# A change to a kernel

A Trainium2 kernel in raw Bass. Each change is traced through the code before it is run; then its result is given, and at the end why.

## The inputs

From the reference program:

~~~python
D_MODEL = 1024
BATCH = 1
SEQ = 512
DEPTH = 1
EPS = 1e-6
CHUNK = 128
SSD_INNER = D_MODEL
SSD_HEADDIM = 64
SSD_HEADS = SSD_INNER // SSD_HEADDIM
SSD_GROUPS = 2
SSD_STATE = 128
SSD_CONV = 4
SSD_CONV_DIM = SSD_INNER + 2 * SSD_GROUPS * SSD_STATE
LRU_WIDTH = D_MODEL
LRU_BLOCKS = 4
LRU_BLOCK = LRU_WIDTH // LRU_BLOCKS
LRU_CONV = 4
LRU_C = 8.0
RET_HEADS = 4
RET_QK_DIM = D_MODEL // (2 * RET_HEADS)
RET_V_DIM = D_MODEL // RET_HEADS
RET_WIDTH = RET_HEADS * RET_V_DIM
ROPE_BASE = 10000.0
FFN_DIM = 3 * D_MODEL
FFN_CONV = 3
N_BRANCHES = 3
IN_SPLITS = (SSD_INNER, SSD_CONV_DIM, SSD_HEADS, LRU_WIDTH, LRU_WIDTH,
             RET_HEADS * RET_QK_DIM, RET_HEADS * RET_QK_DIM, RET_WIDTH, RET_WIDTH,
             N_BRANCHES * D_MODEL)
IN_PROJ_DIM = sum(IN_SPLITS)
DEPTH_2 = 2
N_A_LAYERS = DEPTH_2 // 2
N_B_LAYERS = DEPTH_2 - N_A_LAYERS
D_FF = 2816
FFN_HALF = 0.5
MEM_TOKENS = 256
MEM_HEADS = 4
MEM_HEAD_DIM = 64
MEM_WIDTH = MEM_HEADS * MEM_HEAD_DIM
def setup_inputs(seed=0):
    out = dict(first_inputs(seed))
    for name, value in second_inputs(seed + 1).items():
        if name != "x":
            out[name + "_2"] = value
    return out
def setup_inputs(seed=0):
    import zlib
    import numpy as np
    out = dict(_drawn_inputs(seed))
    spreads = {}
    factors = {'ssd_conv_b': 2.708,
     'ssd_norm': 3.94,
     'lru_b_a': 8.0,
     'lru_b_i': 8.0,
     'norm_ffn': 2.726,
     'ffn_conv_b': 3.8,
     'mem_norm_g_2': 8.0,
     'g_mem_q_2': 8.0,
     'g_mem_k_2': 8.0,
     'g_q_lora_2': 8.0,
     'g_q_nope_2': 8.0,
     'g_q_rope_2': 8.0,
     'kv_norm_g_2': 8.0,
     'g_ckv_2': 8.0,
     'g_k_nope_2': 8.0,
     'g_k_rope_2': 8.0}
    for name, (base, spread) in spreads.items():
        noise = np.random.default_rng([zlib.crc32(name.encode()), seed]).standard_normal(out[name].shape)
        drawn = base * np.exp(spread * noise) if base else spread * noise
        out[name] = __import__('jax').numpy.asarray(drawn.astype(out[name].dtype))
    for name, factor in factors.items():
        out[name] = (out[name] * factor).astype(out[name].dtype)
    return out
~~~

## The kernel

This version passes the check below. Parts that the changes do not touch are left out, as marked.

~~~python
from contextlib import ExitStack
import numpy as np
import concourse.bass as bass
from concourse import mybir
F32 = mybir.dt.float32
F32R = mybir.dt.float32r
I32 = mybir.dt.int32
ALU = mybir.AluOpType
ACT = mybir.ActivationFunctionType
AX = mybir.AxisListType
P = 128
S = 512
D = 1024
DT = D // P
CH = S // P
EPS = 1e-6
KB = 8
# ... lines 18 to 21 left out
XBC = 12
LRU_BLOCKS, LRU_C = 4, 8.0
RET_HEADS, RET_DK = 4, 128
# ... lines 25 to 30 left out
WIDTH = [S - P * c for c in range(CH)]
BANK_CHUNKS = [(5, (0,)), (6, (1, 3)), (7, (2,))]
OFF = [0, WIDTH[0], WIDTH[0] + WIDTH[1] + WIDTH[3], WIDTH[0] + WIDTH[1]]
CAUSAL = sum(WIDTH)
# ... lines 35 to 41 stand in the diff
    ("s0b_in", 44, 44, 22), ("s0b_out", 24, 8, 8),
    ("s1a_in0", 8, 8, 4), ("ckv", 3, 3, 0), ("s1a_in", 36, 36, 18), ("s1a_out", 24, 8, 8),
    ("mla_in", 5, 5, 0), ("mem1", 4, 4, 2), ("mem1_pv", 0, 2, 2), ("ukv", 3, 12, 0), ("uq", 5, 9, 0),
    ("mla_pv", 0, 6, 6), ("wo1", 8, 8, 8),
    ("s1b_in", 44, 44, 22), ("s1b_out", 24, 8, 8),
# ... lines 47 to 56 left out
ST, PANELS = schedule()
# ... lines 58 to 68 left out
def at(c, i, step):
    return c if i is None else i * step + c
def pick(buf, c, i, step):
    if i is None:
        return buf[:, c]
    return buf[:, bass.ds(i * step + c, 1)].rearrange("p a n -> p (a n)")
def col(vec, c, i, step):
    return vec[:, c:c + 1] if i is None else vec[:, bass.ds(i * step + c, 1)]
class Steps:
    def __init__(self, sem):
        self.sem, self.n, self.reg = sem, 0, None
    def up(self, ins):
        ins.then_inc(self.sem, 1)
# ... lines 82 to 89 left out
def build(nc, A, out):
    with ExitStack() as ctx:
        def sb(stack, name, shape, dt=F32):
            return stack.enter_context(nc.sbuf_tensor(name, shape, dt))
        def sem(name):
            return ctx.enter_context(nc.semaphore(name))
# ... lines 96 to 98 left out
        h_hi = sb(ctx, "h_hi", [P, DT, S], F32R)
        h_lo = sb(ctx, "h_lo", [P, DT, S], F32R)
        x = sb(ctx, "x", [P, DT, S])
        stage = sb(ctx, "stage", [P, 2, S])
# ... lines 103 to 105 left out
        rstd = sb(ctx, "rstd", [P, S])
# ... lines 107 to 110 left out
        small = sb(ctx, "small", [P, 164])
        mat = {name: mats[:, j] for j, name in enumerate(MATS)}
        with ExitStack() as one:
# ... lines 114 to 117 left out
            with ExitStack() as r1:
                xbc = sb(r1, "xbc", [P, XBC, S])
                cb = sb(r1, "cb", [P, SSD_GROUPS, CAUSAL])
                decay = sb(r1, "decay", [P, 2, CAUSAL])
                dt_rows = sb(r1, "dt_rows", [SSD_HEADS, 2, S])
            with ExitStack() as r1:
                qk = sb(r1, "qk", [P, DT, S])
                v_tok = sb(r1, "v_tok", [P, CH, D])
                sgl = sb(r1, "sgl", [P, DT, S])
            with ExitStack() as r1:
                mg_hi = sb(r1, "mg_hi", [P, DT, S], F32R)
                mg_lo = sb(r1, "mg_lo", [P, DT, S], F32R)
                x_in = sb(r1, "x_in", [P, DT, S])
            r1 = one.enter_context(ExitStack())
            sb(r1, "region1", [P, 3 * DT, S])
            with ExitStack() as r2:
                br_hi = sb(r2, "br_hi", [P, DT, S], F32R)
                br_lo = sb(r2, "br_lo", [P, DT, S], F32R)
                with ExitStack() as r3:
                    sg = sb(r3, "sg", [P, DT, S])
                with ExitStack() as r3:
                    scores = sb(r3, "ret_scores", [P, 2, CAUSAL])
# ... lines 140 to 147 left out
            spare = sb(one, "spare", [P, 2, S])
# ... lines 149 to 178 left out
        ps = ctx.enter_context(nc.psum_tensor("ps", [P, 8, S], F32))
# ... lines 180 to 188 left out
        drained = sem("drained")
        posted = sem("posted")
        conv_done = sem("conv_done")
# ... lines 192 to 207 left out
        act_done = sem("act_done")
        acs_ready = sem("acs_ready")
        bcast_done = sem("bcast_done")
        decay_done = sem("decay_done")
# ... lines 212 to 227 left out
        eps_col = small[:, 160:161]
        whole = [(5, 0), (6, 0), (7, 0), (6, WIDTH[1])]
        def bank(t):
            return ps[:, t % BANKS]
# ... lines 232 to 238 stand in the diff
            tail = int(ST[name].n + ST[name].panels == PANELS)
            loops = times - head - tail
            if peel:
                body(None, 0)
            if loops == 1:
                body(None, head)
            else:
                with eng.Fori(0, loops) as i:
                    if steps:
                        steps[0].enter(i, steps[1])
                    body(i, head)
                if steps:
                    steps[0].leave(loops)
            if tail:
                body(None, times - 1)
# ... lines 254 to 272 left out
        def _(pool):
            done = ST["br0"].s + 8
            pool.wait_ge(posted, done)
            pool.dma_start(rope_r[:], A["rope_r"]).then_inc(side_loaded, 16)
            pool.wait_ge(side_loaded, 16)
            pool.dma_start(tmp[:], A["ret_decay"]).then_inc(side_loaded, 16)
            pool.wait_ge(side_loaded, 32)
            pool.wait_ge(posted, ST["ret_y"].s + 8)
            pool.dma_start(x_in[:], A["x"]).then_inc(side_loaded, 16)
            pool.wait_ge(side_loaded, 48)
            pool.wait_ge(posted, ST["s0a_out"].s + 8)
            pool.dma_start(mem_x[:], A["mem"]).then_inc(side_loaded, 16)
            pool.wait_ge(side_loaded, 64)
            pool.wait_ge(posted, ST["s1a_out"].s + 8)
# ... lines 287 to 290 left out
            for t in range(DT):
                pool.wait_ge(posted, last.s + t + 1)
# ... lines 293 to 295 left out
        def _(pe):
# ... lines 297 to 299 left out
            squares = [0]
# ... lines 301 to 309 left out
            def bank_free(t, i=None, step=0):
                if t >= BANKS:
                    pe.wait_ge(drained, at(t - BANKS + 1, i, step))
            def tile_part(n, t, hi, lo, part, parts, ktiles, i=None, nstep=0, tstep=0, ready=None, cols=S):
                pe.wait_ge(lo_ready, at(n + 1, i, nstep))
                if part == 0:
                    bank_free(t, i, tstep)
                ks = range(part * KB, min(part * KB + KB, ktiles))
                for k in ks:
                    if ready:
                        pe.wait_ge(ready[0], ready[1](k))
                    mm = three(bank(t)[:, 0:cols], *blocks(n, k - part * KB), hi[:, k], lo[:, k],
                               k == 0, k == ktiles - 1)
                mm.then_inc(panel_done, 1)
            def gemm(name, hi, lo, ready=None, ktiles=KB, groups=None, after_first=None):
                st, parts = ST[name], -(-ktiles // KB)
                def body(i, o):
                    for b in range(4):
                        for part in range(parts):
                            tile_part(st.n + (4 * o + b) * parts + part, st.t + 4 * o + b, hi, lo, part, parts, ktiles,
                                      i, 4 * parts, 4, ready if b == 0 else None)
                        if after_first and i is None and o == b == 0:
                            after_first()
                if groups is None:
                    repeat(pe, name, 4, body, peel=after_first is not None)
                for o in groups or ():
                    body(None, o)
            def h_tile(k):
                return hs[0] - DT + k + 1
            def norm_sum(ready, value, cols=S, tiles=DT):
# ... lines 340 to 342 left out
                nc.tensor.matmul(ps[:, AUX, 0:cols], ONES, acc[:, 0:cols], start=True, stop=True).then_inc(ss_done, 1)
                norms[0] += 1
                hs[0] += tiles
            def late_sum(two=False):
                late[0] += DT
                norm_sum(tile_squared, late[0], tiles=0)
                if two:
                    nc.tensor.matmul(ps[:, AUX + 1], ONES, spare[:, 0], start=True, stop=True).then_inc(ss_done, 1)
# ... lines 351 to 359 left out
            def small_norm(sets):
                for tiles, ones, cols in sets:
                    dst = aux_tile()
                    for j in range(tiles):
                        pe.wait_ge(sq_ready, squares[0] + j + 1)
# ... lines 365 to 368 left out
            def attention(t0, nheads, width, score, value, tile_of):
                n = nheads * CH
                pe.wait_ge(aux_used, aux[0])
                def scores_of(u):
                    if units[0] + u >= 2:
                        pe.wait_ge(exp_done, units[0] + u - 1)
                    score(ps[:, AUX + 1 + u % 2], u // CH, u % CH).then_inc(scored, 1)
                scores_of(0)
                scores_of(1)
                for u in range(n):
# ... lines 379 to 387 left out
                    if lc == CH - 1:
                        pe.wait_ge(pt_copied, units[0] + u + 1)
                        t, first, last = tile_of(hd)
# ... lines 391 to 402 left out
            for b in range(LRU_BLOCKS):
                n, t = st.n + 3 * b, st.t + 6 * b
                pe.wait_ge(lo_ready, n + 1)
                pe.wait_ge(conv_done, conv0 + 2 * b + 2)
                for m in range(4):
                    bank_free(t + m)
                    for k in range(2):
                        mm = three(bank(t + m), *blocks(n, 2 * m + k), xb_hi[:, 2 * b + k], xb_lo[:, 2 * b + k],
                                   k == 0, k == 1)
                mm.then_inc(panel_done, 1)
                for j in range(2):
                    tile_part(n + 1 + j, t + 4 + j, h_hi, h_lo, 0, 1, KB)
# ... lines 415 to 421 stand in the diff
                    for c in cs:
                        mm = nc.tensor.matmul(dst[:, o:o + WIDTH[c]], xbc[:, 8 + g, P * c:P * c + P],
                                              xbc[:, 10 + g, P * c:S], start=True, stop=True)
                        o += WIDTH[c]
# ... lines 426 to 433 left out
            for c in range(CH):
                nc.tensor.transpose(dst[:, 16 * c:16 * c + 16], dt_rows[:, 0, P * c:P * c + P], IDENT[0:16, 0:16])
                mm = nc.tensor.transpose(dst[:, 64 + 16 * c:80 + 16 * c], acs[:, OFF[c]:OFF[c] + P], IDENT[0:16, 0:16])
            mm.then_inc(aux_done, 1)
# ... lines 438 to 447 stand in the diff
                    nc.tensor.matmul(dst, sel, acs_lo[:, lo:hi], start=False, stop=True)
                    for c in cs:
                        o = OFF[c] - lo
                        mm = nc.tensor.matmul(dst[:, o:o + P], ident_r[:], neg_r[:, 0], start=False, stop=True,
                                              skip_group_check=True)
                mm.then_inc(bcast_done, 1)
            spread(0)
            for hd in range(SSD_HEADS):
                if hd + 1 < SSD_HEADS:
                    spread(hd + 1)
                t, rows = st.t + hd // 2, slice(SSD_P * (hd % 2), SSD_P * (hd % 2) + SSD_P)
                if hd % 2 == 0:
                    bank_free(t)
# ... lines 461 to 467 stand in the diff
            norm_sum(posted, ST["z"].s + 8)
            gemm("gate0", h_hi, h_lo, groups=[1])
            gemm("br0", br_hi, br_lo, (h_ready, h_tile))
            gemm("qk", h_hi, h_lo)
            gemm("v", h_hi, h_lo)
            for j in range(DT):
                tile_part(ST["g"].n + j, ST["g"].t + j, h_hi, h_lo, 0, 1, KB)
                dst = aux_tile()
                pe.wait_ge(drained, ST["qk"].t + j + 1)
                nc.tensor.matmul(dst, mat["pair_turn"], qk[:, j], start=True, stop=True).then_inc(aux_done, 1)
                dst = aux_tile()
                pe.wait_ge(drained, ST["v"].t + j + 1)
# ... lines 480 to 493 left out
            for hd in range(RET_HEADS):
                if hd + 1 < RET_HEADS:
# ... lines 496 to 510 stand in the diff
            gemm("f1_out", mid1_hi, mid1_lo, (posted, lambda k: ST["f1_in"].s + k + 1), F1)
            def ffn(name, ready, two=False):
                gemm(name + "_in", h_hi, h_lo, ready, after_first=lambda: late_sum(two))
                gemm(name + "_out", mid_hi, mid_lo, (posted, lambda k: ST[name + "_in"].s + k + 1), F2)
            def half(hd):
                return slice(64 * (hd % 2), 64 * (hd % 2) + 64)
            def memory(l):
# ... lines 518 to 521 left out
                for j in range(2):
                    pe.wait_ge(drained, st.t + 2 + j + 1)
# ... lines 524 to 527 left out
                pe.wait_ge(small_normed, squares[0])
# ... lines 529 to 560 left out
                tile_part(st.n + j, st.t + j, h_hi, h_lo, 0, 1, KB, ready=new_x("s1a_out") if j == 0 else None)
# ... lines 562 to 578 left out
            for hd in range(MLA_HEADS):
                pe.wait_ge(drained, ST["ukv"].t + 2 * hd + 2)
# ... lines 581 to 604 left out
            def mla_score(dst, hd, lc):
# ... lines 606 to 608 left out
                return nc.tensor.matmul(dst[:, w - P:w], ident_r[:], neg_r[:, 1], start=False, stop=True,
                                        skip_group_check=True)
# ... lines 611 to 622 left out
        def _(act):
            norms, aux, roots, squares, units, pvs, rets = [0], [0], [0], [0], [0], [0], [0]
            def split(n, i=None, step=0):
                if n >= PANELS:
                    return
                r = n % RAW
                act.wait_ge(w_loaded[r], at(16 * (n // RAW + 1), i, 4 * step))
                if n >= HL:
                    act.wait_ge(panel_done, at(n - HL + 1, i, step))
                nc.scalar.activation(w_hi[:, n % HL], raw[:, r], ACT.Copy).then_inc(hi_ready, 1)
            def drain(n, t, dst, i=None, step=0, tstep=0, func=ACT.Copy, rows=slice(0, P), cols=S, bias=0.0):
                act.wait_ge(panel_done, at(n + 1, i, step))
                nc.scalar.activation(dst, bank(t)[rows, 0:cols], func, bias=bias).then_inc(drained, 1)
# ... lines 636 to 639 left out
            def gemm(name, dst, func=ACT.Copy, parts=1, groups=None):
                st = ST[name]
                def body(i, o):
                    for b in range(4):
                        for part in range(parts):
                            n = st.n + (4 * o + b) * parts + part
                            split(n + 1, i, 4 * parts)
                        drain(n, st.t + 4 * o + b, dst(4 * o + b, i), i, 4 * parts, 4, func)
                if groups is None:
                    repeat(act, name, 4, body)
                for o in groups or ():
                    body(None, o)
            def to_stage(name):
                return lambda c, i: stage_slot(ST[name].s + c, i, 4)
            def to_pad(name):
                def room(c, i):
                    cv = CV[name] + c
                    if cv >= 2:
                        act.wait_ge(conv_done, at(cv - 1, i, 4))
# ... lines 659 to 665 left out
            def small_roots(sets):
                for tiles, dim, cols in sets:
                    aux[0] += 1
                    act.wait_ge(aux_done, aux[0])
                    nc.scalar.activation(tmp[:, squares[0] % 4, 0:cols], ps[:, AUX + (aux[0] - 1) % 4, 0:cols], ACT.Sqrt,
                                         bias=eps_col, scale=1.0 / dim).then_inc(small_rms, 1)
                    squares[0] += tiles
            def attention(st, nheads, width, scale, last_of_tile):
# ... lines 674 to 681 left out
                def out_tile():
# ... lines 683 to 686 left out
                    nc.scalar.activation(dst, bank(st.t + t), ACT.Copy).then_inc(drained, 1)
                    tiles[0] += 1
                for u in range(n):
# ... lines 690 to 693 left out
                    nc.scalar.activation(probs[:, u % 2, 0:w], ps[:, AUX + 1 + u % 2, 0:w], ACT.Exp,
                                         bias=small[:, 144 + u % 4:145 + u % 4], scale=scale,
                                         accum_out=small[:, 148 + u % 4:149 + u % 4]).then_inc(exp_done, 1)
# ... lines 697 to 705 left out
            nc.scalar.activation(small[0:16, 8:9], vcol("ssd_a_log", 0)[0:16], ACT.Exp).then_inc(sp_exp, 1)
            act.wait_ge(sp_in, 1)
            nc.scalar.activation(small[:, 24:32], small[:, 24:32], ACT.Exp).then_inc(sp_exp, 1)
# ... lines 709 to 713 left out
            for b in range(LRU_BLOCKS):
                n, t = st.n + 3 * b, st.t + 6 * b
                split(n + 1)
                if b:
                    act.wait_ge(posted, st.s + 2 * b)
                for m in range(4):
                    bias = vcol("lru_b_a" if m < 2 else "lru_b_i", 2 * b + m % 2)
                    drain(n, t + m, tmp[:, m], func=ACT.Sigmoid, bias=bias)
                act.wait_ge(drained, t + 2)
# ... lines 723 to 725 left out
                for m in range(2):
                    act.wait_ge(lru_gate, 4 * b + m + 1)
                    nc.scalar.activation(spare[:, m], tmp[:, m], ACT.Sqrt).then_inc(lru_gate, 1)
                for j in range(2):
                    split(n + 2 + j)
# ... lines 731 to 744 stand in the diff
            act.wait_ge(sp_in, 2)
            nc.scalar.activation(decay[0:16, 0, S:2 * S], decay[0:16, 0, S:2 * S], ACT.Exp).then_inc(sp_exp, 1)
            gemm("br1", to_stage("br1"))
# ... lines 748 to 750 left out
            def pair_out(p):
                dst = stage_slot(st.s + p)
                act.wait_ge(y_done, 2 * p + 2)
                nc.scalar.activation(dst, bank(st.t + p), ACT.Copy).then_inc(drained, 1)
            for hd in range(SSD_HEADS):
# ... lines 756 to 766 stand in the diff
            gemm("z", to_stage("z"), ACT.Silu)
            gemm("gate0", lambda c, i: pick(sg, c, i, 4), ACT.Sigmoid, groups=[0])
            root()
            gemm("gate0", lambda c, i: pick(sg, c, i, 4), ACT.Sigmoid, groups=[1])
# ... lines 771 to 774 left out
            for j in range(DT):
                split(st.n + j + 1)
                aux[0] += 2
                act.wait_ge(aux_done, aux[0])
                drain(st.n + j, st.t + j, sgl[:, j], func=ACT.Silu)
# ... lines 780 to 791 stand in the diff
                st = ST[name]
                def body(i, o):
                    for pr in range(2):
                        n, s = st.n + 4 * o + 2 * pr, st.s + 2 * o + pr
                        split(n + 1, i, 4)
                        if first and i is None and o == pr == 0:
                            first()
                        split(n + 2, i, 4)
                        ready(2 * o + pr, i)
                        nc.scalar.activation(tmp[:, s % 2], tmp[:, s % 2], func).then_inc(act_done, 1)
                repeat(act, name, 4, body, peel=first is not None)
            gates("f1_in", ACT.Gelu_apprx_tanh,
                  lambda c, i: act.wait_ge(conv_done, at(CV["f1_in"] + c + 1, i, 2)), root)
            gemm("f1_out", to_stage("f1_out"), parts=3)
            def silus(name, first=None):
                gates(name, ACT.Silu, lambda c, i: act.wait_ge(drained, at(ST[name].t + 2 * c + 1, i, 4)), first)
            def ffn(name, first=root):
                silus(name + "_in", first)
                gemm(name + "_out", to_stage(name + "_out"), parts=3)
            def two_roots():
                root()
                act.wait_ge(ms_ready, 1)
                nc.scalar.activation(spare[:, 1], spare[:, 1], ACT.Sqrt, bias=eps_col, scale=1.0 / D).then_inc(rms_done, 1)
                norms[0] += 1
            def memory(l):
                st = ST[f"mem{l}"]
                root(D, MEM, spare[:, 0])
                act.wait_ge(drained, st.t)
                for j in range(4):
                    split(st.n + j + 1)
                    dst = mem_k[:, j] if j < 2 else stage_slot(st.s + j - 2)[:, 0:MEM]
                    drain(st.n + j, st.t + j, dst, cols=MEM)
# ... lines 824 to 848 left out
            for g in range(3):
                split(st.n + g + 1)
                for m in range(4):
                    hd = 2 * g + m // 2
                    drain(st.n + g, st.t + 4 * g + m, (q_nope if m % 2 else k_nope)[:, hd])
# ... lines 854 to 858 left out
            for g in range(5):
                split(st.n + g + 1)
                for m in range(min(2, st.tiles - 2 * g)):
                    k = 2 * g + m
                    drain(st.n + g, st.t + k, q_nope[:, k] if k < MLA_HEADS else q_rope[:, k - MLA_HEADS])
# ... lines 864 to 871 left out
        def _(dve):
            v = nc.vector
            steps = Steps(dve_step)
            aux, norms, squares, roots, units = [0], [0], [0], [0], [0]
            def done(ins):
                steps.up(ins)
                dve.wait_ge(dve_step, steps.value())
            def split(n, i=None, step=0):
                if n >= PANELS:
                    return
                dve.wait_ge(hi_ready, at(n + 1, i, step))
                v.tensor_tensor(w_lo[:, n % HL], raw[:, n % RAW], w_hi[:, n % HL].bitcast(F32), ALU.subtract)\
                    .then_inc(lo_ready, 1)
            def halves(hi, lo, src, sem=None):
                done(v.tensor_copy(hi, src))
                ins = v.tensor_tensor(lo, src, hi.bitcast(F32), ALU.subtract)
                if sem is None:
                    done(ins)
                else:
# ... lines 891 to 896 stand in the diff
                    for b in range(4):
                        for part in range(parts):
                            split(st.n + (4 * o + b) * parts + part + 1, i, 4 * parts)
                        if post:
                            drained_tile(st.t + 4 * o + b, i, 4)
                            post(4 * o + b, i)
                        if before:
                            before(4 * o + b)
                if groups is None:
                    repeat(dve, name, 4, body, (steps, 4 * nsteps))
                for o in groups or ():
                    body(None, o)
            def square_sum(src, final, cols=S, scratch=None):
                sq = (tmp[:, 3] if scratch is None else scratch)[:, 0:cols]
                done(v.tensor_tensor(sq, src, src, ALU.mult))
                ins = v.tensor_tensor(acc[:, 0:cols], acc[:, 0:cols], sq, ALU.add)
                if final is None:
                    done(ins)
                else:
                    ins.then_inc(final, 1)
            def clear_acc():
                done(v.memset(acc[:], 0.0))
            def reciprocal_root(cols=S, r=rstd):
# ... lines 920 to 922 left out
            def scaled(n, t, dst, i=None, step=0, scale=rstd[:]):
                dve.wait_ge(panel_done, at(n + 1, i, step))
                v.tensor_tensor(dst, bank(t), scale, ALU.mult).then_inc(drained, 1)
            def times_gain(hi, lo, src, gain, sem):
# ... lines 927 to 935 left out
            def convolve(dst, src, taps, weight, bias, c, i, step, final, first):
# ... lines 937 to 941 left out
                for k in range(1, taps):
                    ins = v.scalar_tensor_tensor(out=dst, in0=src[:, first + k:first + k + S], scalar=w[k], in1=dst,
# ... lines 944 to 946 left out
                    else:
                        ins.then_inc(final, 1)
# ... lines 949 to 965 left out
            def small_norm(sets):
                for tiles, _, cols in sets:
                    for k, tile in enumerate(tiles):
                        v.tensor_tensor(tmp[:, (squares[0] + k) % 4, 0:cols], tile, tile, ALU.mult).then_inc(sq_ready, 1)
# ... lines 970 to 982 left out
                dve.wait_ge(small_normed, squares[0])
# ... lines 984 to 1011 left out
            def residual(scale, name, gain, base=None, squares=False):
                st = ST[name]
                def post(c, i):
                    src = stage[:, (st.s + c) % 2]
                    xt = pick(x, c, i, 4)
                    old = xt if base is None else pick(base, c, i, 4)
                    ins = v.scalar_tensor_tensor(out=xt, in0=src, scalar=scale, in1=old, op0=ALU.mult, op1=ALU.add)
                    if gain is None:
                        ins.then_inc(posted, 1)
                        if squares:
                            dve.wait_ge(posted, at(st.s + c + 1, i, 4))
                            square_sum(xt, tile_squared)
                        return
                    done(ins)
                    times_gain(pick(h_hi, c, i, 4), pick(h_lo, c, i, 4), xt, gain(c, i), posted)
                    square_sum(xt, tile_squared)
                return post
# ... lines 1029 to 1047 left out
            v.tensor_scalar(small[:, 0:8], neg, LRU_C / 2, None, ALU.mult).then_inc(lam_ready, 1)
# ... lines 1049 to 1057 left out
            for b in range(LRU_BLOCKS):
# ... lines 1059 to 1061 left out
                for m in range(2):
# ... lines 1063 to 1072 left out
                    drained_tile(t + 4 + m)
# ... lines 1074 to 1084 left out
            drained_tile(ST["dt"].t)
# ... lines 1086 to 1090 left out
            def first_branch(c, i):
                v.tensor_tensor(pick(x, c, i, 4), pick(sg, c, i, 4), stage[:, (ST["br1"].s + c) % 2], ALU.mult)\
                    .then_inc(posted, 1)
# ... lines 1094 to 1099 left out
            for g in range(SSD_GROUPS):
                for cs in ((0,), (1, 3), (2,)):
                    src, o = aux_tile(), 0
                    for c in cs:
                        ins = v.tensor_copy(cb[:, g, OFF[c]:OFF[c] + WIDTH[c]], src[:, o:o + WIDTH[c]])
                        o += WIDTH[c]
                    ins.then_inc(aux_used, 1)
# ... lines 1107 to 1111 left out
            v.tensor_scalar(small[:, 80:144], src[:, 64:128], -1.0, None, ALU.mult).then_inc(aux_used, 1)
            st = ST["ssd_y"]
            def pair_in(p):
                drained_tile(st.t + p)
# ... lines 1116 to 1122 stand in the diff
                    ins = v.scalar_tensor_tensor(out=decay[:, hd % 2, rows], in0=decay[:, hd % 2, rows],
                                                 scalar=small[:, 16 + 16 * c + hd:17 + 16 * c + hd], in1=cb[:, g, rows],
                                                 op0=ALU.mult, op1=ALU.mult)
                ins.then_inc(m_ready, 1)
                if hd and hd % 2 == 0:
                    pair_in(hd // 2 - 1)
            pair_in(SSD_HEADS // 2 - 1)
            clear_acc()
            def gate_z(c, i):
# ... lines 1132 to 1141 stand in the diff
                        halves(pick(mg_hi, c, i, 4), pick(mg_lo, c, i, 4), m, posted)
                    else:
                        ins.then_inc(posted, 1)
                return post
# ... lines 1146 to 1154 left out
            for j in range(DT):
                split(ST["g"].n + j + 1)
                turned = aux_tile()
                scale = 1.0 if j < RET_HEADS else RET_DK ** -0.5
# ... lines 1159 to 1165 left out
            def mask(hd):
# ... lines 1167 to 1169 left out
                for c in range(CH):
                    b, o = whole[c]
                    ins = v.tensor_tensor(scores[:, hd % 2, OFF[c]:OFF[c] + WIDTH[c]], ps[:, b, o:o + WIDTH[c]],
                                          tmp[:, hd, 0:WIDTH[c]], ALU.mult)
                ins.then_inc(ret_masked, 1)
            mask(0)
            for hd in range(RET_HEADS):
                if hd + 1 < RET_HEADS:
                    mask(hd + 1)
# ... lines 1179 to 1186 stand in the diff
                    y = spare[:, j]
# ... lines 1188 to 1207 stand in the diff
                        drained_tile(t + 1, i, 4)
# ... lines 1209 to 1215 stand in the diff
                cv = CV["f1_in"] + c
                scaled(n, t, cpad[:, cv % 2, 4:], i, 4)
                drained_tile(t, i, 4)
                convolve(g, cpad[:, cv % 2], 3, lambda k, c, i, s: vcol("ffn_conv_w", F1 * k + c, i, s),
                         lambda c, i, s: vcol("ffn_conv_b", c, i, s), c, i, 2, conv_done, 2)
            repeat(dve, "f1_in", 4, two_halves("f1_in", f1_conv, (mid1_hi, mid1_lo), reciprocal_root), (steps, 8), True)
            def gain2(l, which):
                return lambda k, i=None: vcol("norm_g_2", 8 * (3 * l + which) + k, i, 4)
            def unnormed(c, i):
                xt, z, final, gain = pick(x, c, i, 4), tmp[:, 2], vcol("norm_final", c, i, 4), gain2(0, 0)(c, i)
                done(v.tensor_tensor(xt, xt, stage[:, (ST["f1_out"].s + c) % 2], ALU.add))
                done(v.tensor_scalar(z, xt, final, None, ALU.mult))
                times_gain(pick(h_hi, c, i, 4), pick(h_lo, c, i, 4), z, gain, posted)
                square_sum(xt, None)
                done(v.tensor_tensor(z, z, z, ALU.mult))
# ... lines 1231 to 1237 stand in the diff
                done(v.tensor_tensor(spare[:, 1], ps[:, AUX + 1], rstd[:], ALU.mult))
# ... lines 1239 to 1256 stand in the diff
                for k in range(DT):
                    square_sum(mem_x[:, k], acc_ready if k == DT - 1 else None, MEM)
            def memory(l, cat):
# ... lines 1260 to 1264 left out
                drained_tile(st.t + 1)
                gq, gk = vcol("g_mem_q_2", l), vcol("g_mem_k_2", l)
                small_norm([([mem_k[:, j]], [gk], MEM) for j in range(2)] + [([qm[:, j]], [gq], S) for j in range(2)])
                for j in range(2):
                    src = aux_tile()
                    v.tensor_copy(mem_v[:, 0, P * j:P * j + P], src[:, 0:P]).then_inc(posted, 1)
# ... lines 1271 to 1279 stand in the diff
                if j:
                    split(n + 1)
                scaled(n, t, tmp[:, j % 2])
                split(n + 2)
                scaled(n + 1, t + 1, stage[:, 0])
                drained_tile(t + 1)
# ... lines 1286 to 1290 left out
                drained_tile(t + 2)
                done(v.tensor_tensor(tmp[:, 3], tmp[:, 2], stage[:, 1], ALU.mult))
                halves(cat_hi[:, j], cat_lo[:, j], tmp[:, 3], posted)
            for j in range(2):
                split(ST["qm0"].n + j + 1)
                scaled(ST["qm0"].n + j, ST["qm0"].t + j, qm[:, j])
# ... lines 1297 to 1303 stand in the diff
                    times_gain(mid_hi[:, 14 + k], mid_lo[:, 14 + k], x[:, k], vcol("kv_norm_g_2", k), h_ready)
            swiglu("s1a_in0", reciprocal_root, behind=kv_input)
            for j in range(3):
                split(ST["ckv"].n + j + 1)
# ... lines 1308 to 1318 stand in the diff
            memory_squares(80)
            memory(1, (h_hi, h_lo))
            dve.wait_ge(side_loaded, 96)
            angle, turns, part = tmp[:, 0], tmp[:, 1], tmp[:, 2]
# ... lines 1323 to 1328 left out
            for k, quarter in ((0, 0.25), (1, 0.0)):
# ... lines 1330 to 1335 left out
                ins = v.tensor_scalar(rope2[:, k], part, -3.1415925, None, ALU.max)
                if k:
                    ins.then_inc(sin_in, 1)
# ... lines 1339 to 1363 left out
            drained_tile(ST["uq"].t + 8)
            small_norm([([q_nope[:, hd]], [gq], S) for hd in range(4)])
            small_norm([([q_nope[:, hd]], [gq], S) for hd in range(4, 6)])
            small_norm([([q_rope[:, j]], [gr], S) for j in range(3)])
            for j in range(3):
                turn(q_rope[:, j])
# ... lines 1370 to 1376 stand in the diff
def panels_of(w, ktiles=KB):
    k, n = w.shape
    parts = -(-ktiles // KB)
    full = np.zeros((parts * KB * P, n), np.float32)
# ... lines 1381 to 1387 left out
def wide(w, to=P):
# ... lines 1389 to 1391 left out
def weight_stream(I):
# ... lines 1393 to 1395 left out
    part, o = {}, 0
    for name, n in names:
        part[name], o = w[:, o:o + n], o + n
# ... lines 1399 to 1414 left out
    def ffn(l, j):
        w13, w2 = I["ffn_w13_2"][l, j], I["ffn_w2_2"][l, j]
        half2 = F2 * P
        return [interleave(panels_of(w13[:, :half2]), panels_of(w13[:, half2:])), panels_of(w2, F2)]
    s1a_in, s1a_out = ffn(1, 0)
# ... lines 1420 to 1478 left out
~~~

## The check

Each version is built for the chip and then run in the instruction-level simulator with its race detector on. The run must end, and the outputs must be finite and agree with the reference within bounds. A version can fail by a data race, a semaphore race, a deadlock, NaN or inf, wrong values, a read of memory that it has not written, or a refusal by the build. The simulator fills memory that was never written with NaN and refuses most reads of bytes that still belong to an earlier tile.

## Change 1, to the kernel above

~~~diff
--- before.py
+++ after.py
@@ -35,7 +35,7 @@
 STAGES = [
     ("lru_x", 8, 8, 0), ("gate1", 8, 8, 0), ("lru", 12, 24, 8), ("xbc", 12, 12, 0), ("dt", 1, 1, 0),
     ("br1", 8, 8, 8), ("ssd_y", 0, 8, 8), ("z", 8, 8, 8), ("gate0", 8, 8, 0), ("br0", 8, 8, 8),
-    ("qk", 8, 8, 0), ("v", 8, 8, 0), ("g", 8, 8, 0), ("ret_y", 0, 8, 8), ("gate2", 8, 8, 0), ("br2", 8, 8, 8),
+    ("qk", 8, 8, 0), ("v", 8, 8, 0), ("g", 8, 8, 0), ("ret_y", 8, 16, 8), ("br2", 8, 8, 8),
     ("wo", 8, 8, 8), ("f1_in", 48, 48, 24), ("f1_out", 24, 8, 8),
     ("s0a_in", 44, 44, 22), ("s0a_out", 24, 8, 8),
     ("conv", 18, 18, 6), ("qm0", 2, 2, 0), ("mem0", 4, 4, 2), ("mem0_pv", 0, 2, 2), ("wo0", 8, 8, 8),
@@ -232,7 +232,7 @@
         def vcol(name, c, i=None, step=0):
             return col(vec, VCOL[name] + c, i, step)
         CV = {"lru_x": 0, "xbc": 8, "f1_in": 20}
-        GATES = {"f1_in": 3, "s0a_in": 27, "s0b_in": 49, "s1a_in0": 71, "s1a_in": 75, "s1b_in": 93}
+        GATES = {"f1_in": 12, "s0a_in": 36, "s0b_in": 58, "s1a_in0": 80, "s1a_in": 84, "s1b_in": 102}
         def repeat(eng, name, group, body, steps=None, peel=False):
             times = ST[name].tiles // group
             head = int(peel)
@@ -415,7 +415,7 @@
             gemm("xbc", h_hi, h_lo)
             tile_part(ST["dt"].n, ST["dt"].t, h_hi, h_lo, 0, 1, KB)
             gemm("br1", br_hi, br_lo, (posted, lambda k: ST["lru"].s + k + 1))
-            pe.wait_ge(act_done, 3)
+            pe.wait_ge(act_done, XBC)
             for g in range(SSD_GROUPS):
                 for cs in ((0,), (1, 3), (2,)):
                     dst, o = aux_tile(), 0
@@ -438,10 +438,10 @@
             st = ST["ssd_y"]
             pe.wait_ge(aux_used, aux[0])
             def spread(hd):
-                if hd:
-                    pe.wait_ge(decay_done, hd)
                 sel = ident_r[0:16, hd:hd + 1].to_broadcast([16, P])
-                for b, cs in BANK_CHUNKS:
+                for j, (b, cs) in enumerate(BANK_CHUNKS):
+                    if hd:
+                        pe.wait_ge(decay_done, 3 * hd - 2 + j)
                     lo, hi = OFF[cs[0]], OFF[cs[-1]] + WIDTH[cs[-1]]
                     dst = ps[:, b, 0:hi - lo]
                     nc.tensor.matmul(dst, sel, acs_hi[:, lo:hi], start=True, stop=False)
@@ -461,7 +461,8 @@
                 pe.wait_ge(m_ready, hd + 1)
                 for c in range(CH):
                     mm = nc.tensor.matmul(bank(t)[rows, P * c:S], xs_tok[:, c, SSD_P * hd:SSD_P * hd + SSD_P],
-                                          decay[:, hd % 2, OFF[c]:OFF[c] + WIDTH[c]], start=c == 0, stop=True, skip_group_check=c > 0)
+                                          decay[:, hd % 2, OFF[c]:OFF[c] + WIDTH[c]], start=c == 0, stop=True,
+                                          skip_group_check=c > 0)
                 mm.then_inc(y_done, 1)
             gemm("z", h_hi, h_lo)
             gemm("gate0", h_hi, h_lo, groups=[0])
@@ -496,15 +497,17 @@
                     ret_scores(hd + 1)
                 pe.wait_ge(ret_masked, hd + 1)
                 for j in range(2):
-                    t = st.t + 2 * hd + j
+                    t = st.t + 4 * hd + j
                     bank_free(t)
                     f = P * (2 * hd + j)
                     for c in range(CH):
                         mm = nc.tensor.matmul(bank(t)[:, P * c:S], v_tok[:, c, f:f + P],
-                                              scores[:, hd % 2, OFF[c]:OFF[c] + WIDTH[c]], start=c == 0, stop=True, skip_group_check=c > 0)
+                                              scores[:, hd % 2, OFF[c]:OFF[c] + WIDTH[c]], start=c == 0, stop=True,
+                                              skip_group_check=c > 0)
                     mm.then_inc(ret_done, 1)
+                for j in range(2):
+                    tile_part(st.n + 2 * hd + j, st.t + 4 * hd + 2 + j, h_hi, h_lo, 0, 1, KB)
                 norm_sum(acc_ready, 2 + hd, tiles=0)
-            gemm("gate2", h_hi, h_lo)
             gemm("br2", br_hi, br_lo, (posted, lambda k: ST["ret_y"].s + k + 1))
             gemm("wo", mg_hi, mg_lo, (posted, lambda k: ST["br2"].s + k + 1))
             gemm("f1_in", h_hi, h_lo, new_x("wo"), after_first=late_sum)
@@ -731,14 +734,20 @@
                     drain(n + 1 + j, t + 4 + j, stage_slot(st.s + 2 * b + j), func=ACT.Gelu_apprx_tanh)
             st = ST["xbc"]
             pad_of = to_pad("xbc")
+            def silu(c, i=None):
+                act.wait_ge(conv_done, at(CV["xbc"] + c + 1, i, 4))
+                tile = pick(xbc, c, i, 4)
+                nc.scalar.activation(tile, tile, ACT.Silu).then_inc(act_done, 1)
             def xbc_body(i, o):
                 for b in range(4):
-                    split(st.n + b + 1, i, 4)
-                    drain(st.n + b, st.t + b, pad_of(b, i), i, 4, 4)
-                act.wait_ge(conv_done, i * 4 + (CV["xbc"] + 4))
-                group = xbc[:, bass.ds(i * 4, 4)].rearrange("p a n -> p (a n)")
-                nc.scalar.activation(group, group, ACT.Silu).then_inc(act_done, 1)
-            repeat(act, "xbc", 4, xbc_body)
+                    c = 4 * o + b
+                    split(st.n + c + 1, i, 4)
+                    drain(st.n + c, st.t + c, pad_of(c, i), i, 4, 4)
+                    if c >= 2:
+                        silu(c - 2, i)
+            repeat(act, "xbc", 4, xbc_body, peel=True)
+            silu(XBC - 2)
+            silu(XBC - 1)
             n, t = ST["dt"].n, ST["dt"].t
             split(n + 1)
             drain(n, t, decay[0:16, 0, 0:S], func=ACT.Identity, rows=slice(0, 16), bias=vcol("ssd_dt_bias", 0)[0:16])
@@ -756,11 +765,12 @@
                 act.wait_ge(bcast_done, hd + 1)
                 if hd >= 2:
                     act.wait_ge(y_done, hd - 1)
-                for c in range(CH):
-                    b, o = whole[c]
-                    ins = nc.scalar.activation(decay[:, hd % 2, OFF[c]:OFF[c] + WIDTH[c]], ps[:, b, o:o + WIDTH[c]],
-                                               ACT.Exp, bias=small[:, 80 + 16 * c + hd:81 + 16 * c + hd])
-                ins.then_inc(decay_done, 1)
+                for b, cs in BANK_CHUNKS:
+                    for c in cs:
+                        o = OFF[c] - OFF[cs[0]]
+                        ins = nc.scalar.activation(decay[:, hd % 2, OFF[c]:OFF[c] + WIDTH[c]], ps[:, b, o:o + WIDTH[c]],
+                                                   ACT.Exp, bias=small[:, 80 + 16 * c + hd:81 + 16 * c + hd])
+                    ins.then_inc(decay_done, 1)
                 if hd and hd % 2 == 0:
                     pair_out(hd // 2 - 1)
             pair_out(SSD_HEADS // 2 - 1)
@@ -780,12 +790,15 @@
             st = ST["ret_y"]
             for hd in range(RET_HEADS):
                 for j in range(2):
-                    k = 2 * hd + j
+                    k, t = 2 * hd + j, st.t + 4 * hd + j
                     dst = stage_slot(st.s + k)
                     act.wait_ge(ret_done, k + 1)
-                    nc.scalar.activation(dst, bank(st.t + k), ACT.Copy).then_inc(drained, 1)
+                    nc.scalar.activation(dst, bank(t), ACT.Copy).then_inc(drained, 1)
+                for j in range(2):
+                    k = 2 * hd + j
+                    split(st.n + k + 1)
+                    drain(st.n + k, st.t + 4 * hd + 2 + j, qk[:, hd + 4 * j], func=ACT.Sigmoid)
                 root(D // RET_HEADS)
-            gemm("gate2", lambda c, i: pick(sg, c, i, 4), ACT.Sigmoid)
             gemm("br2", to_stage("br2"))
             gemm("wo", to_stage("wo"))
             def gates(name, func, ready, first=None):
@@ -891,6 +904,17 @@
                     ins.then_inc(sem, 1)
             def drained_tile(t, i=None, step=0):
                 dve.wait_ge(drained, at(t + 1, i, step))
+            def x_gemm(name, post, nsteps, parts=1):
+                st = ST[name]
+                split(st.n + 1)
+                def body(i, o):
+                    for b in range(4):
+                        c = 4 * o + b
+                        for part in range(parts):
+                            split(st.n + c * parts + part + 2, i, 4 * parts)
+                        drained_tile(st.t + c, i, 4)
+                        post(c, i)
+                repeat(dve, name, 4, body, (steps, 4 * nsteps))
             def gemm(name, post, nsteps, parts=1, groups=None, before=None):
                 st = ST[name]
                 def body(i, o):
@@ -1116,7 +1140,7 @@
                 v.scalar_tensor_tensor(out=xbc[:, p], in0=xbc[:, p], scalar=vcol("ssd_d", p), in1=stage[:, (st.s + p) % 2],
                                        op0=ALU.mult, op1=ALU.add).then_inc(posted, 1)
             for hd in range(SSD_HEADS):
-                dve.wait_ge(decay_done, hd + 1)
+                dve.wait_ge(decay_done, 3 * hd + 3)
                 g = hd * SSD_GROUPS // SSD_HEADS
                 for c in range(CH):
                     rows = slice(OFF[c], OFF[c] + WIDTH[c])
@@ -1132,10 +1156,10 @@
                 y = pick(xbc, c, i, 4)
                 done(v.tensor_tensor(y, y, stage[:, (ST["z"].s + c) % 2], ALU.mult))
                 square_sum(y, posted)
-            def next_branch(name, split_out=False):
+            def next_branch(name, split_out=False, gate=lambda c, i: pick(sg, c, i, 4)):
                 def post(c, i):
                     part, m = tmp[:, 2 + c % 2], pick(x, c, i, 4)
-                    done(v.tensor_tensor(part, pick(sg, c, i, 4), stage[:, (ST[name].s + c) % 2], ALU.mult))
+                    done(v.tensor_tensor(part, gate(c, i), stage[:, (ST[name].s + c) % 2], ALU.mult))
                     ins = v.tensor_tensor(m, m, part, ALU.add)
                     if split_out:
                         done(ins)
@@ -1179,8 +1203,10 @@
                 clear_acc()
                 for j in range(2):
                     k = 2 * hd + j
-                    drained_tile(st.t + k)
+                    drained_tile(st.t + 4 * hd + j)
                     square_sum(stage[:, (st.s + k) % 2], acc_ready if j else None, scratch=spare[:, 0])
+                for j in range(2):
+                    split(st.n + 2 * hd + j + 1)
                 reciprocal_root()
                 for j in range(2):
                     k = 2 * hd + j
@@ -1188,20 +1214,20 @@
                     done(v.tensor_tensor(y, stage[:, (st.s + k) % 2], rstd[:], ALU.mult))
                     done(v.tensor_tensor(y, y, sgl[:, k], ALU.mult))
                     halves(br_hi[:, k], br_lo[:, k], y, posted)
-            gemm("gate2", None, 0)
-            gemm("br2", next_branch("br2", True), 3)
+            gemm("br2", next_branch("br2", True, lambda c, i: qk[:, c // 2 + 4 * (c % 2)]), 3, groups=(0, 1))
             clear_acc()
             dve.wait_ge(side_loaded, 48)
-            gemm("wo", residual(1.0, "wo", lambda c, i: vcol("norm_ffn", c, i, 4), x_in), 3)
+            x_gemm("wo", residual(1.0, "wo", lambda c, i: vcol("norm_ffn", c, i, 4), x_in), 3)
             def two_halves(name, first_half, mid, first=None, scale=rstd[:], behind=None):
                 st = ST[name]
                 def body(i, o):
                     for pr in range(2):
                         n, t, s = st.n + 4 * o + 2 * pr, st.t + 4 * o + 2 * pr, st.s + 2 * o + pr
                         c, g = 2 * o + pr, tmp[:, s % 2]
-                        split(n + 1, i, 4)
                         if first and i is None and c == 0:
                             first()
+                        else:
+                            split(n + 1, i, 4)
                         first_half(n, t, c, g, i)
                         split(n + 2, i, 4)
                         scaled(n + 1, t + 1, stage[:, s % 2], i, 4, scale)
@@ -1209,7 +1235,7 @@
                         dve.wait_ge(act_done, at(GATES[name] + c + 1, i, 2))
                         done(v.tensor_tensor(g, g, stage[:, s % 2], ALU.mult))
                         halves(pick(mid[0], c, i, 2), pick(mid[1], c, i, 2), g, posted)
-                        if behind:
+                        if behind and i is None:
                             behind(c)
                 return body
             def f1_conv(n, t, c, g, i):
@@ -1231,7 +1257,7 @@
                 v.tensor_tensor(spare[:, 0], spare[:, 0], z, ALU.add).then_inc(tile_squared, 1)
             clear_acc()
             done(v.memset(spare[:, 0], 0.0))
-            gemm("f1_out", unnormed, 6, parts=3)
+            x_gemm("f1_out", unnormed, 6, parts=3)
             def two_roots():
                 reciprocal_root()
                 dve.wait_ge(ss_done, norms[0] + 1)
@@ -1239,18 +1265,20 @@
                 v.tensor_tensor(spare[:, 1], spare[:, 1], rstd[:], ALU.mult).then_inc(ms_ready, 1)
                 reciprocal_root(r=spare[:, 1])
                 done(v.tensor_tensor(spare[:, 1], spare[:, 1], rstd[:], ALU.mult))
-                for k in range(DT):
+            def norm_x(c):
+                for k in range(4 * c, 4 * c + 4) if c < 2 else ():
                     ins = v.scalar_tensor_tensor(out=x[:, k], in0=x[:, k], scalar=vcol("norm_final", k), in1=rstd[:],
                                                  op0=ALU.mult, op1=ALU.mult)
-                done(ins)
+                    if k % 4 == 3:
+                        done(ins)
             def swiglu(name, first=None, scale=rstd[:], behind=None):
                 repeat(dve, name, 4, two_halves(name, lambda n, t, c, g, i: scaled(n, t, g, i, 4, scale),
                                                 (mid_hi, mid_lo) if name != "s1a_in" else (mid_hi[:, 4:], mid_lo[:, 4:]),
                                                 first, scale, behind), (steps, 4), first is not None)
-            def ffn(name, gain, first=reciprocal_root, scale=rstd[:]):
-                swiglu(name + "_in", first, scale)
+            def ffn(name, gain, first=reciprocal_root, scale=rstd[:], behind=None):
+                swiglu(name + "_in", first, scale, behind)
                 clear_acc()
-                gemm(name + "_out", residual(0.5, name + "_out", gain), 3 if gain else 0, parts=3)
+                x_gemm(name + "_out", residual(0.5, name + "_out", gain), 3 if gain else 0, parts=3)
             def memory_squares(loaded):
                 clear_acc()
                 dve.wait_ge(side_loaded, loaded)
@@ -1271,9 +1299,8 @@
                     v.tensor_copy(mem_v[:, 1, P * j:P * j + P], src[:, P:2 * P]).then_inc(aux_used, 1)
                 attention(ST[f"mem{l}_pv"], MEM_HEADS, lambda lc: MEM, MEM_D ** -0.5, lambda hd: hd % 2 == 1,
                           lambda t: (cat[0][:, CONV_T + t], cat[1][:, CONV_T + t]))
-            ffn("s0a", gain2(0, 1), two_roots, spare[:, 1])
+            ffn("s0a", gain2(0, 1), two_roots, spare[:, 1], norm_x)
             st = ST["conv"]
-            split(st.n + 1)
             reciprocal_root()
             for j in range(CONV_T):
                 n, t = st.n + 3 * j, st.t + 3 * j
@@ -1297,7 +1324,7 @@
             memory_squares(64)
             memory(0, (cat_hi, cat_lo))
             clear_acc()
-            gemm("wo0", residual(1.0, "wo0", gain2(0, 2)), 3)
+            x_gemm("wo0", residual(1.0, "wo0", gain2(0, 2)), 3)
             ffn("s0b", gain2(1, 0))
             def kv_input(c):
                 for k in range(2 * c, 2 * c + 2):
@@ -1308,11 +1335,12 @@
                 scaled(ST["ckv"].n + j, ST["ckv"].t + j, ckv[:, j] if j < 2 else krope[:, 0])
             swiglu("s1a_in")
             clear_acc()
-            gemm("s1a_out", residual(0.5, "s1a_out", gain2(1, 1)), 3, parts=3)
+            x_gemm("s1a_out", residual(0.5, "s1a_out", gain2(1, 1)), 3, parts=3)
             for j in range(5):
-                split(ST["mla_in"].n + j + 1)
                 if j == 0:
                     reciprocal_root()
+                else:
+                    split(ST["mla_in"].n + j + 1)
                 scaled(ST["mla_in"].n + j, ST["mla_in"].t + j, cq[:, j] if j < 3 else qm[:, j - 3])
             small_norm([([ckv[:, 0], ckv[:, 1]], [vcol("g_ckv_2", 0), vcol("g_ckv_2", 1)], S),
                         ([krope[:, 0]], [vcol("g_k_rope_2", 0)], S)])
@@ -1370,7 +1398,7 @@
             attention(ST["mla_pv"], MLA_HEADS, lambda lc: P * (lc + 1), QK_DIM ** -0.5, lambda hd: True,
                       lambda t: (h_hi[:, t], h_lo[:, t]))
             clear_acc()
-            gemm("wo1", residual(1.0, "wo1", None, squares=True), 1)
+            x_gemm("wo1", residual(1.0, "wo1", None, squares=True), 1)
             for k in range(DT):
                 times_gain(h_hi[:, k], h_lo[:, k], x[:, k], gain2(1, 2)(k), h_ready)
             ffn("s1b", None)
~~~

### Trace

1. The diff, in order.
- STAGES: `ret_y` becomes 8 panels, 16 tiles, 8 posts, and `gate2` disappears.
- GATES: every base rises by 9.
- PE: `act_done` wait 3 → XBC.
- PE `spread`: `decay_done` waits per chunk, PSUM banks 5, 6, 7.
- PE `ssd_y`: line wrap only.
- PE `ret_y`: y tiles at `st.t + 4*hd + j`, gate panels between heads, `gemm("gate2")` removed.
- ACT `xbc`: Silu per tile, two tiles behind, in place on `xbc`, increments `act_done`.
- ACT decay: Exp in `BANK_CHUNKS` order, three increments per head.
- ACT `ret_y`: gates drained into `qk[:, hd + 4*j]`, where they went to `sg`.
- DVE: new `x_gemm`, which splits one panel further ahead than `gemm`.
- DVE: `decay_done` wait 3*hd+3. `next_branch` takes a gate. `ret_y` splits two panels per head. `br2` reads gates from `qk`.
- DVE: `wo`, `f1_out`, the `_out` stages, `wo0`, `wo1` use `x_gemm`. Leading splits are dropped after them.
- DVE: normalisation of `x` moves to `norm_x`, run behind `s0a_in`.

2. Counts of the stage table. Old `ret_y` plus `gate2` had 0+8 panels, 8+8 tiles, 8+0 posts; the new row has 8, 16, 8. Later n, t and s are unchanged, and the panel stream keeps its order.

3. Xbc Silu. Is a `silu` early or missing? 12 tiles in groups of 4 with a peel: the peeled body gives c=0..3 and silu 0, 1. `Fori(0, 2)` with o=1 gives silu 2..5 at i=0 and 6..9 at i=1. The two trailing calls give 10 and 11, so 12 increments. `silu(c)` waits for conv_done 8+c+1, which depends only on a drain already issued. No cycle. PE's `act_done` 12 covers all tiles. GATES base 3+9=12 and `s0a_in` 27+9=36 agree.

4. Decay. After chunk j of head hd-1 the count is 3*(hd-1)+j+1 = 3*hd-2+j, exactly PE's wait. For hd=1 it is 1, 2, 3; for hd=15 it is 43, 44, 45. DVE's 3*hd+3 is the whole head. Offsets: bank 6 holds chunk 1 at 0 and chunk 3 at OFF[3]-OFF[1]=WIDTH[1], matching `whole`. The Trainium skill says ScalarE's queue is strict FIFO, so the three counts mean what the waits assume. PE then writes bank 5 while ACT reads bank 6: different banks.

5. Retention panels. Is panel `ret_y.n` split? The `g` loop's last `split(ST["g"].n + 8)` is that panel. DVE at head hd splits n+2hd+1 and n+2hd+2; the last is n+8, `br2`'s first, which the `br2` gemm expects (its body begins at +1). ACT splits the same indices, before each drain. PE's gate tile waits on lo_ready, DVE's split waits on hi_ready, and ACT reaches its split after the y drains. DVE sends `acc_ready` before its splits, and `root` follows ACT's gate drains. PE sends `norm_sum` after its gate tiles. No cycle is visible.

6. Does the gate drain overwrite score operands? At head hd it writes `qk[:, hd]` and `qk[:, hd+4]`. PE issued `ret_scores(hd)` one head earlier, and the drain waits for `panel_done` of a later matmul. The Trainium skill says matmuls complete in program order, so that head's scores have been read. Head hd+1 uses other indices if its operands are q at hd+1 and k at hd+5; the body of `ret_scores` is left out. Nothing printed contradicts it.

7. The gate read. `lambda c, i: qk[:, c // 2 + 4 * (c % 2)]` for c=0..7 gives indices 0, 4, 1, 5, 2, 6, 3, 7. The write of k=2hd+j goes to hd+4j, giving the same list. The mapping agrees, and ACT's drained count for `br2` tile c follows all the gate drains.

8. Do gates survive until they are read? Allocation: one `with ExitStack() as r1:` holds `qk` [P, DT, S], `v_tok`, `sgl` and closes. The next opens with `mg_hi = sb(r1, "mg_hi", [P, DT, S], F32R)`, then `mg_lo`, `x_in`. After it `region1` [P, 3*DT, S] reserves the same span. Both stacks start with the same free space, and `qk` and `mg_hi` are each first with 8*512*4 = 16384 bytes per partition. So `mg_hi[:, c]` occupies the bytes of `qk[:, c]`. Formerly `qk` was dead at `br2`, its gates being in `sg`.

9. `br2` by hand. `groups=(0, 1)` runs c=0..7 with i=None. `post(c)` multiplies the gate by `stage`, adds into `m`, then runs `halves(pick(mg_hi, c, i, 4), ...)`.
- c=0: reads qk 0, writes mg_hi 0. Harmless.
- c=1: reads qk 4, writes mg_hi 1, the bytes of qk 1.
- c=2: reads qk 1, the gate for channel tile 2. It now holds the rounded merged value of tile 1, not a sigmoid. Then it writes mg_hi 2.
- c=3: reads qk 5, intact, writes mg_hi 3.
- c=4: reads qk 2, lost at c=2. c=6: reads qk 3, lost at c=3.
- c=5 and c=7 read qk 6 and 7 before mg_hi 6 and 7 are written. Intact.
Three of eight tiles carry wrong gates.

10. Is it a race or an unwritten read instead? The overwriting `tensor_copy` and the later read are both on DVE, with `done(...)` and its wait between, so they are ordered. The bytes hold finite, written floats. PE's `wo` reads `mg_hi[:, k]` only after its post. The effect is values: `m` for tiles 2, 4, 6 gains stage times an unbounded merged value where a factor in (0, 1) belongs. `wo` spreads that over every channel of `x`.

11. `x_gemm`. It splits +1, then c*parts+part+2, ending at the next stage's n+1. Followers: `f1_in`, `s0a_in`, `s0b_in`, `s1a_in0`, `s1b_in` all have `first` and skip that split. `conv` lost its split, and `mla_in` skips at j=0. At c, DVE waits for ACT's split c+2, which ACT issues before asking for the next stage slot. For `s1b_out` the peeled tail meets `n >= PANELS`. No count is off; ACT's lines around `conv` and `mla_in` are left out.

12. `norm_x`. `s0a_in` has 44/4=11 trips: the peeled one has i=None and calls c=0 and 1, covering k=0..7; looped trips skip it. `rstd` is still the root used by the removed loop. `s1a_in0` runs both groups with i=None, so `kv_input` still sees c=0..3.

13. Weighing. Everything but the gate storage closes. The `qk`/`mg_hi` overlay corrupts tiles 2, 4 and 6 on every schedule, ordered and finite, with errors the size of the signal. The remaining doubt is placement by the allocator, which the closed stacks and the `region1` reservation leave little room for. The forecast is wrong values.

Verdict before the run: it gives wrong values (chance of passing: 5 in 100).

### Result

The version read memory that it had not written, or went out of bounds.

~~~text
RuntimeError: Attempt to read data for sbuf tensor qk (id: 29) accessed memory that's potentially conflicting with
  - mg_hi (line 93, 
~~~

## Trying a fix

Steps 8 and 9 found this fault. The message's `qk` is the gate that `br2` reads, and `mg_hi` is the tensor written over its bytes, likely first met at c=2. Step 10 forecast wrong values, but the simulator refuses the read. The message is cut after "line 93".

~~~diff
--- before.py
+++ after.py
@@ -126,7 +126,7 @@
                 sgl = sb(r1, "sgl", [P, DT, S])
             with ExitStack() as r1:
+                x_in = sb(r1, "x_in", [P, DT, S])
+                mg_lo = sb(r1, "mg_lo", [P, DT, S], F32R)
                 mg_hi = sb(r1, "mg_hi", [P, DT, S], F32R)
-                mg_lo = sb(r1, "mg_lo", [P, DT, S], F32R)
-                x_in = sb(r1, "x_in", [P, DT, S])
             r1 = one.enter_context(ExitStack())
             sb(r1, "region1", [P, 3 * DT, S])
@@ -278,5 +278,5 @@
             pool.dma_start(tmp[:], A["ret_decay"]).then_inc(side_loaded, 16)
             pool.wait_ge(side_loaded, 32)
-            pool.wait_ge(posted, ST["ret_y"].s + 8)
+            pool.wait_ge(posted, ST["br2"].s + 8)
             pool.dma_start(x_in[:], A["x"]).then_inc(side_loaded, 16)
             pool.wait_ge(side_loaded, 48)
~~~

`mg_hi` now lies over `sgl`, which DVE last reads in `ret_y`, and `mg_lo` stays over `v_tok`. Only `x_in` covers the gates, and its load waits for all eight `br2` posts. DVE waits for `side_loaded` 48 only after `br2`, so no cycle appears. The space total and the counts are unchanged. What remains is a left-out use of `x_in` or of these addresses, or a second fault hidden behind the first; both look unlikely. Chance of passing: 84 in 100.

The patched version passed the check.

The run confirms that the new order of the three tensors together with the later `x_in` load passes the check. It tested neither hunk alone, and the patched version was not run on a chip. The patch cures the fault and keeps the gates in `qk`. It gives up the overlap of the `x_in` load with `br2`. A buffer of their own for the gates would be another place, if space allows.

## Why change 1 failed

The deciding rule is the check's: most reads of bytes that belong to another tile are refused, whatever they hold. Before the change, `br2` took its gates from `sg`, and nothing read `qk` once `br2` wrote its merged halves.

By the code, a chip would be harmed: the gates of tiles 2, 4 and 6 are overwritten before use (not run).

The trace in hindsight. Steps 8 and 9 found the overlay, the three lost gates and the order of events correctly. Step 10 went wrong in choosing the kind of failure. It asked whether this was an unwritten read and closed with "The bytes hold finite, written floats", then "The effect is values". That tests only the NaN-fill half of the checker's rule. The other half concerns ownership: most reads through one tensor's name of bytes last written under another are refused. The two names and the write before the read were already on the page, so the stated check gives a refused read before any output could be compared. Step 13 carried the same error into the forecast. The patched version's pass bears out the overlay as the cause.

To carry over. When a change lengthens the life of data in a buffer whose region is reused under another name, list the writes through the new name against the remaining reads through the old one. In this simulator most such reads are refused before values are compared, even when ordered and finite.
